# A change to a kernel

A Trainium2 kernel in raw Bass. Each change is traced through the code before it is run; then its result is given, and at the end why.

## The inputs

From the reference program:

~~~python
D_MODEL = 1024
BATCH = 1
SEQ = 256
DEPTH = 2
CHUNK = 64
Q_BLOCK = 128
MLA_HEADS = 8
MLA_NOPE = 64
MLA_ROPE = 32
MLA_V = 64
Q_LORA = 384
KV_LORA = 256
ROPE_THETA = 10000.0
SB_HEADS = 8
SB_DIM = 64
C_HEADS = 16
C_DIM = 64
LEFT_CHUNKS = 8
BAND = (LEFT_CHUNKS + 1) * CHUNK
REL_CLIP = 256
D_FF = -(-8 * D_MODEL // (3 * 256)) * 256
EVEN_IN = Q_LORA + KV_LORA + MLA_ROPE + 3 * SB_HEADS * SB_DIM
MIX_EVEN = MLA_HEADS * MLA_V + SB_HEADS * SB_DIM
MIX_ODD = C_HEADS * C_DIM
N_EVEN = (DEPTH + 1) // 2
N_ODD = DEPTH // 2
RMS_EPS = 1e-6
DEPTH_2 = 1
N_META = 16
D_CONV = D_MODEL
CONV_WIDTH = 31
N_HEADS = 8
HEAD_DIM = 128
N_KV_HEADS = 2
N_IDX_HEADS = 8
IDX_DIM = 64
TOPK_MAX = 256
D_FF_2 = 2816
FFN_CONV_WIDTH = 3
EPS = 1e-6
META_BONUS = 1e30
COLS = (
    2 * D_CONV,
    N_HEADS * HEAD_DIM,
    N_KV_HEADS * HEAD_DIM,
    N_KV_HEADS * HEAD_DIM,
    N_IDX_HEADS * IDX_DIM,
    IDX_DIM,
    N_IDX_HEADS,
    2 * D_MODEL,
)
D_IN_PROJ = sum(COLS)
def setup_inputs(seed=0):
    out = dict(first_inputs(seed))
    for name, value in second_inputs(seed + 1).items():
        if name != "x":
            out[name + "_2"] = value
    return out
def setup_inputs(seed=0):
    import zlib
    import numpy as np
    out = dict(_drawn_inputs(seed))
    spreads = {}
    factors = {'ev_g_cq': 5.797,
     'ev_g_ckv': 4.306,
     'od_rel_bias': 9.857,
     'conv_ln_g_2': 2.795,
     'conv_ln_b_2': 8.0,
     'conv_dw_b_2': 8.0,
     'ffn_dw_b_2': 8.0}
    for name, (base, spread) in spreads.items():
        noise = np.random.default_rng([zlib.crc32(name.encode()), seed]).standard_normal(out[name].shape)
        drawn = base * np.exp(spread * noise) if base else spread * noise
        out[name] = __import__('jax').numpy.asarray(drawn.astype(out[name].dtype))
    for name, factor in factors.items():
        out[name] = (out[name] * factor).astype(out[name].dtype)
    return out
~~~

## The kernel

This version passes the check below. Parts that the changes do not touch are left out, as marked.

~~~python
from contextlib import ExitStack
import numpy as np
import concourse.bass as bass
from concourse import mybir
F32 = mybir.dt.float32
F32R = mybir.dt.float32r
BF16 = mybir.dt.bfloat16
ACT = mybir.ActivationFunctionType
ALU = mybir.AluOpType
AX = mybir.AxisListType.X
P = 128
SEQ, D, META = 256, 1024, 16
T1, T2 = SEQ, SEQ + META
KT = D // P
DFF = 2816
FT = DFF // P
UC = 256
UNIT = KT * UC
AHEAD = 3
EPS = 1e-6
MLA_H, NOPE, ROPE_D, VD = 8, 64, 32, 64
QL, KVL = 384, 256
SB_H, C_H, HD = 8, 16, 64
DH, KVH, IH, ID = 128, 2, 8, 64
TOPK = min(256, T2 // 4)
CONV_W, CHUNK = 31, 64
# ... lines 27 to 34 left out
GAINS = {}
# ... lines 36 to 39 left out
def shape_constants():
# ... lines 41 to 47 left out
    def tables(dim, n):
        half = dim // 2
        inv = np.float32(10000.0) ** (-np.arange(0, dim, 2, dtype=np.float32) / np.float32(dim))
        ang = np.arange(n, dtype=np.float32)[:, None] * inv[None, :].astype(np.float32)
        rows = (np.arange(P) % dim) % half
# ... lines 53 to 59 stand in the diff
        "seen_mask": np.where(k <= q, 0.0, LOWEST),
    }
    for name, dim, n in (("32", 32, T1), ("128", 128, T2), ("64", 64, T2)):
        parts["cos" + name], parts["sin" + name] = tables(dim, n)
    where, at = {}, 0
    for name, a in parts.items():
        where[name] = (at, a.shape[1])
        at += a.shape[1]
    return np.concatenate([a.astype(np.float32) for a in parts.values()], axis=1), where
def wait(eng, sem, value):
    if isinstance(value, int) and value <= 0:
# ... lines 71 to 80 stand in the diff
        self.dmas = dmas or [1] * units
        plan["units"] += units
# ... lines 83 to 89 stand in the diff
        looped = self.turns - self.peel if self.turns - self.peel > 1 else 0
        if looped:
            with eng.Fori(0, looped) as i:
                for k in range(self.body):
                    yield i, k
        for i in range(looped, self.turns):
            for k in range(self.body):
                yield i, k
        for k in range(self.rest):
            yield self.turns, k
    def unit(self, i, k):
        return i * self.body + (self.u0 + k)
    def loaded(self, i, k):
        if isinstance(i, int):
            n = i * self.body + k
            return self.loads0[(self.u0 + k) % 2] + 16 * sum(
# ... lines 106 to 115 stand in the diff
          w_merge_out_2, ffn_norm_g_2, ffn_up_2, ffn_dw_w_2, ffn_dw_b_2, ffn_down_2,
          final_norm_g_2, constants, where, out, debug=None):
    ctx = ExitStack()
    sems = {}
    def sem(name):
        if name not in sems:
            sems[name] = ctx.enter_context(nc.semaphore(name))
        return sems[name]
# ... lines 124 to 126 left out
    w_hi = [sb(f"w_hi{s}", [P, UNIT], F32R) for s in range(4)]
    w_lo = [sb(f"w_lo{s}", [P, UNIT], F32R) for s in range(4)]
    h = sb("h", [P, KT, T2])
    u_hi = sb("u_hi", [P, KT, T2], F32R)
    u_lo = sb("u_lo", [P, KT, T2], F32R)
    work = sb("work", [P, KT, T2])
# ... lines 133 to 140 left out
    def c(name):
        at, n = where[name]
        return const[:, at:at + n]
    ident, wide_ones = c("ident"), c("ones")
    ones = wide_ones[:, 0:P]
# ... lines 146 to 152 left out
    with ExitStack() as s:
        o1 = sb("o1", [P, 2, D], scope=s)
# ... lines 155 to 214 left out
    acc, left, above, equal = (picks[:, n * 416:(n + 1) * 416] for n in range(4))
    sg_flat = sg4[:].rearrange("p a b c -> p (a b c)")
    def dots(n):
        return sg_flat[:, n * 416:(n + 1) * 416]
# ... lines 219 to 235 stand in the diff
    ph_proj = Phase(plan, 8, 8)
    ph_idx = Phase(plan, 1, 1, dmas=[3])
# ... lines 238 to 244 stand in the diff
    landed, count = [], [0, 0]
    for ph in plan["phases"]:
        for n, d in enumerate(ph.dmas):
            count[(ph.u0 + n) % 2] += 16 * d
# ... lines 249 to 251 left out
    pair_read = [sem(f"pair_read{n}") for n in range(4)]
    def pairs_read(eng, ph):
        for n in range(4):
            wait(eng, pair_read[n], ph.used_after[n])
    def split_hi(ph, i, k):
        t = ph.u0 + (i * ph.body if isinstance(i, int) else 0) + k + AHEAD
        if isinstance(i, int) and t >= units:
            return
        turn = 0 if isinstance(i, int) else i
        nc.scalar.wait_ge(raw_landed[t % 2], turn * (8 * ph.body) + landed[t])
        wait(nc.scalar, unit_done, turn * ph.body + (t - 3))
        nc.scalar.activation(w_hi[t % 4][:], raw[t % 2][:], ACT.Copy).then_inc(hi_done, 1)
    def split_lo(ph, i, k):
        t = ph.u0 + (i * ph.body if isinstance(i, int) else 0) + k + AHEAD
        if isinstance(i, int) and t >= units:
            return
        turn = 0 if isinstance(i, int) else i
        nc.vector.wait_ge(hi_done, turn * ph.body + (t + 1))
# ... lines 270 to 286 stand in the diff
        nc.scalar.wait_ge(sem("ln_done"), one + 1)
        nc.scalar.activation(rstd[:, 0:n], log_ms[:, 0:n], ACT.Exp, scale=-0.5)\
            .then_inc(sem("rstd_done"), 1)
        if split is not None:
            for kt in range(nk):
                nc.scalar.wait_ge(sem("un_done"), at + kt + 1)
# ... lines 293 to 304 stand in the diff
                     ("o1", KT), ("ffn1", KT), ("mix2", KT), ("ln", KT), ("o2", KT),
                     ("merge", KT), ("ffn2", KT)):
# ... lines 307 to 313 stand in the diff
            nc.vector.tensor_tensor(split[1](kt), work[:, kt, 0:n], split[0](kt).bitcast(F32),
                                    ALU.subtract).then_inc(sem("xl_done"), 1)
        nc.vector.wait_ge(sem("rstd_done"), one + 1)
        for kt in range(nk):
            dst = work[:, kt, 0:n] if into is None else into(kt)
            nc.vector.scalar_tensor_tensor(out=dst, in0=src(kt), scalar=gains[:, g0 + kt:g0 + kt + 1],
                                           in1=rstd[:, 0:n], op0=ALU.mult, op1=ALU.mult)\
                .then_inc(sem("un_done"), 1)
            if split is not None and kt >= 1:
# ... lines 323 to 330 stand in the diff
        return lambda kt: u_lo[:, kt, 0:n]
    C1, C2, CF = slice(META, T2), slice(0, T2), slice(META - 2, T2)
    NF = T2 - META + 2
    def h_at(cols):
        return lambda kt: h[:, kt, cols]
    def product(out_ap, pairs, start=True, stop=True):
        for n, (a_h, a_l, b_h, b_l) in enumerate(pairs):
            nc.tensor.matmul(out_ap, a_h, b_h, start=start and n == 0, stop=False)
            nc.tensor.matmul(out_ap, a_h, b_l, start=False, stop=False)
            mm = nc.tensor.matmul(out_ap, a_l, b_h, start=False, stop=stop and n == len(pairs) - 1)
        return mm
    def feature_tile(out_ap, s, nk, n, col, xh, xl, x0=0, start=True, stop=True):
        hi, lo = pw(w_hi[s], nk, n), pw(w_lo[s], nk, n)
        return product(out_ap, [(hi[:, kt, col:col + P], lo[:, kt, col:col + P], xh(x0 + kt), xl(x0 + kt))
                                for kt in range(nk)], start, stop)
    def token_tile(out_ap, s, nk, n, cols, xh, xl, x0=0):
        hi, lo = pw(w_hi[s], nk, n), pw(w_lo[s], nk, n)
        return product(out_ap, [(xh(x0 + kt), xl(x0 + kt), hi[:, kt, cols], lo[:, kt, cols])
                                for kt in range(nk)])
    def begin_unit(ph, i, k):
        s = (ph.u0 + k) % 4
        nc.tensor.wait_ge(lo_done, ph.unit(i, k) + 1)
        if k % ph.group == 0:
            wait(nc.tensor, pair_read[ph.pair(k)], ph.used_before(i, k))
        return s, ph.pair(k)
    def by_tokens(ph, i, k):
        s, p = begin_unit(ph, i, k)
        for b in range(2):
# ... lines 359 to 372 stand in the diff
        mm.then_inc(unit_done, 1)
    def pair_ap(p, n):
        return ps[:, 2 * p:2 * p + 2, 0:n]
    ATT = {"mla": 0, "stick": MLA_H, "chunk": MLA_H + SB_H, "dsa": MLA_H + SB_H + C_H}
    class Attention:
        def __init__(self, name, heads, blocks, dv, banks, bufs, o, lag=1):
            self.soft = {"mla": 0, "chunk": MLA_H, "dsa": MLA_H + C_H}.get(name)
            self.base, self.turns, self.blocks, self.dv, self.lag = ATT[name], heads // 4, blocks, dv, lag
            self.heads = heads
            self.s_banks, self.pt_banks, self.o_banks = banks
            self.p, self.pt, self.stat = bufs
            self.o = o
            self.cols, at = [], 0
            for _, _, keys in blocks:
                self.cols.append(at)
                at += sum(n for _, n in keys)
            self.width = at
            self.tcols, small, large = [], 0, 0
            few = any(n < P for _, _, keys in blocks for _, n in keys)
            for _, nq, keys in blocks:
                row = []
                for _, n in keys:
                    if n < P:
                        row.append((0, small))
                        small += nq
                    else:
                        row.append((1 if few else 0, large))
                        large += nq
                self.tcols.append(row)
            self.parts = ([(META, 0, small)] if few else []) + [(P, 1 if few else 0, large)]
        def steps(self, eng):
            looped = self.turns > 2
            for i in range(1 if looped else self.turns):
                for e in range(4):
                    yield i, e
            if looped:
                with eng.Fori(1, self.turns) as i:
                    for e in range(4):
                        yield i, e
# ... lines 412 to 414 left out
        def S(self, e, b):
            _, nq, keys = self.blocks[b]
            return ps[0:nq, self.s_banks[e % len(self.s_banks)],
                      self.cols[b]:self.cols[b] + sum(n for _, n in keys)]
        def P(self, e, b, key=None):
            _, nq, keys = self.blocks[b]
            at = self.cols[b] + (0 if key is None else sum(n for _, n in keys[:key]))
            n = sum(n for _, n in keys) if key is None else keys[key][1]
            return self.p[0:nq, e % 2, at:at + n]
        def pt_ps(self, e, b, key):
            _, nq, keys = self.blocks[b]
            bank, at = self.tcols[b][key]
            return ps[0:keys[key][1], self.pt_banks[e % 2][bank], at:at + nq]
        def PT(self, e, b, key):
            _, nq, keys = self.blocks[b]
# ... lines 430 to 503 left out
        def dve(self, scale, src, before=None):
# ... lines 505 to 538 left out
    def masked_scores(att, e, b, terms, mask):
# ... lines 540 to 542 left out
        _, nq, keys = att.blocks[b]
# ... lines 544 to 546 left out
    def mla_scores(att, i, e, n):
        nc.tensor.wait_ge(sem("pad_done"), n + (att.base + 1))
        for b, (q0, nq, keys) in enumerate(att.blocks):
            end = keys[-1][0] + keys[-1][1]
            mm = masked_scores(att, e, b, [
# ... lines 552 to 554 left out
    def pair_scores(q, kk, mask):
        def scores(att, i, e, n):
            nc.tensor.wait_ge(sem("pad_done"), n + (att.base + 1))
            for b, (q0, nq, keys) in enumerate(att.blocks):
                end = keys[-1][0] + keys[-1][1]
                mm = masked_scores(att, e, b, [(q[:, e, q0:q0 + nq], kk[:, i * 2 + e // 2, 0:end])], mask)
# ... lines 561 to 565 left out
    def rope_pe(rot, tiles, n, first):
        for t, x_ap in enumerate(tiles):
            wait(nc.tensor, sem("rope_done"), first + t - 1)
            nc.tensor.matmul(ps[:, (first + t) % 2, 0:n], rot, x_ap, start=True, stop=True)\
                .then_inc(sem("rot_done"), 1)
    def rope_dve(tiles, cos, sin, n, first, tmp):
        for t, x_ap in enumerate(tiles):
            at = first + t
            nc.vector.wait_ge(sem("rot_done"), at + 1)
            nc.vector.tensor_tensor(tmp[:, at % 2, 0:n], x_ap, cos, ALU.mult).then_inc(sem("rope_cos"), 1)
            nc.vector.wait_ge(sem("rope_cos"), at + 1)
# ... lines 577 to 595 stand in the diff
    def residual_dve(ph, cols, group=1):
        n = cols.stop - cols.start
        for i, k in ph.steps(nc.vector):
            split_lo(ph, i, k)
            if k % group == group - 1:
                p = ph.pair(k)
                j = i * ph.groups + k // group
                nc.vector.wait_ge(unit_done, ph.unit(i, k) + 1)
                hv = h.rearrange("p (j t) n -> p j t n", t=2)[:, j, :, cols]
                nc.vector.tensor_tensor(hv, hv, pair_ap(p, n), ALU.add).then_inc(pair_read[p], 1)
# ... lines 606 to 614 stand in the diff
            j, s, p = i * 2 + k // 2, (k // 2) % 2, ph.pair(k)
            if k % 2 == 0:
                nc.scalar.wait_ge(unit_done, ph.unit(i, k) + 1)
                wait(nc.scalar, pair_read[ph.pair(k + 1)], ph.used_before(i, k + 1))
                nc.scalar.activation(act_g[:, s], pair_ap(p, T1), ACT.Silu).then_inc(pair_read[p], 1)
            else:
                nc.scalar.wait_ge(pair_read[p], ph.used_before(i, k) + 1)
                nc.scalar.activation(paired(a_hi)[:, j], act_a[:, s], ACT.Copy).then_inc(sem("ffn_hi"), 1)
    def ffn_lo(name, j, s):
        nc.vector.wait_ge(sem("ffn_hi"), j + (FFN[name] + 1))
        nc.vector.tensor_tensor(paired(a_lo)[:, j], act_a[:, s], paired(a_hi)[:, j].bitcast(F32), ALU.subtract)\
            .then_inc(sem("ffn_lo"), 1)
    def ffn_dve(name, ph):
        for i, k in ph.steps(nc.vector):
# ... lines 629 to 633 left out
            gate = ph.pair(k - 1)
            nc.vector.wait_ge(pair_read[gate], ph.used_before(i, k - 1) + 1)
            nc.vector.wait_ge(sem("ffn_lo"), j + (FFN[name] + 1))
            nc.vector.tensor_tensor(act_a[:, s], pair_ap(p, T1), act_g[:, s], ALU.mult)\
# ... lines 638 to 650 stand in the diff
                return w[:, (i * per + k) * UC:(i * per + k + 1) * UC].rearrange("(k p) n -> p k n", p=P)
            whole = w.shape[1] // (per * UC)
            return w[:, 0:whole * per * UC].rearrange("(k p) (i m n) -> p k i m n", p=P, m=per, n=UC)[:, :, i, k, :]
        return unit
# ... lines 655 to 657 left out
    def begin_load(ph, i, k):
        wait(nc.sync, lo_done, ph.unit(i, k) - 1)
# ... lines 660 to 662 left out
    def load(ph, i, k, src, nk=KT, n=UC):
        slot, landed_sem = begin_load(ph, i, k)
        nc.sync.dma_start(pw(slot, nk, n), src).then_inc(landed_sem, 16)
    def load_columns(ph, w):
        src = column_units(w, ph.body)
# ... lines 668 to 673 left out
    def load_down(ph, w):
        src = down_units(w)
# ... lines 676 to 679 left out
    def _(sp):
# ... lines 681 to 685 left out
        for k in range(9):
            if k < 2:
                load(ph_in, 0, k, column_units(w[:, 0:2 * UC], 9)(0, k))
            elif k == 2:
                slot, landed_sem = begin_load(ph_in, 0, k)
                v, u = pw(slot, KT, UC), w.rearrange("(k p) n -> p k n", p=P)
                nc.sync.dma_start(v[:, :, 0:P], u[:, :, 2 * UC:rope_col]).then_inc(landed_sem, 16)
                for r in range(4):
                    at = P + r * ROPE_D
                    nc.sync.dma_start(v[:, :, at:at + ROPE_D], u[:, :, rope_col:b_col]).then_inc(landed_sem, 16)
# ... lines 696 to 725 left out
        v, u, at = pw(slot, KT, 2 * ID + IH), w.rearrange("(k p) n -> p k n", p=P), 2 * D + 8 * UC
# ... lines 727 to 780 left out
    def _(act):
        rows = sem("rows_landed")
        for name, src in (("mix", g_mix), ("ffn", g_ffn), ("final", g_final.unsqueeze(0)), ("cq", ev_g_cq),
                          ("ckv", ev_g_ckv), ("mix2", mix_norm_g_2), ("ln_g", conv_ln_g_2),
                          ("ln_b", conv_ln_b_2), ("dw_b", conv_dw_b_2), ("ffn2", ffn_norm_g_2),
                          ("final2", final_norm_g_2.unsqueeze(0))):
# ... lines 787 to 802 left out
        for i, k in ph_in.steps(act):
# ... lines 804 to 806 left out
            src = pair_ap(p, T1)
# ... lines 808 to 820 left out
            a.then_inc(pair_read[p], 1)
        pairs_read(act, ph_in)
        cols = slice(0, T1)
        norm_act("cq", lambda kt: lat[:, kt, :], 3, cols, QL, (lambda kt: lat_hi[:, kt, :],))
        act.wait_ge(sem("xl_done"), split_at["cq"] + 3)
        norm_act("ckv", lambda kt: lat[:, 3 + kt, :], 2, cols, KVL, (lambda kt: lat_hi[:, 3 + kt, :],))
        for i, k in ph_lat.steps(act):
# ... lines 828 to 838 left out
            a.then_inc(pair_read[p], 1)
        mla.act((NOPE + ROPE_D) ** -0.5, mla.S)
        def softplus_log(n, e):
            b0 = n + (stk.base + 1)
            bank = ps[:, stk.s_banks[e], 0:stk.width]
            act.wait_ge(sem("at_scores"), b0)
            wait(act, sem("st_sp"), n - 1)
            nc.scalar.activation(stick[:, e % 2, 0, :], bank, ACT.Abs).then_inc(sem("st_abs"), 1)
# ... lines 847 to 852 left out
        def stick_weights(n, e):
            act.wait_ge(sem("st_t"), n + 1)
            wait(act, sem("at_pt"), n + (stk.base - 1))
            nc.scalar.activation(p1[:, e % 2, 0:stk.width], stick[:, e % 2, 4, :], ACT.Exp).then_inc(sem("at_p"), 1)
        for i, e in stk.steps(act):
            softplus_log(stk.head(i, e), e)
            if (m := stk.head(i, e, 1)) is not None:
                stick_weights(m, (e - 1) % 4)
            if (m := stk.head(i, e, 2)) is not None:
                stk.copies(m, (e - 2) % 4)
        stick_weights(SB_H - 1, 3)
# ... lines 864 to 876 stand in the diff
            act.wait_ge(unit_done, ph_qk.unit(i, k) + 1)
            nc.scalar.activation(paired(qk_c)[:, i * 4 + k], pair_ap(p, T1), ACT.Copy).then_inc(pair_read[p], 1)
        for i, k in ph_v.steps(act):
            split_hi(ph_v, i, k)
            p = ph_v.pair(k)
            act.wait_ge(unit_done, ph_v.unit(i, k) + 1)
# ... lines 883 to 897 stand in the diff
                p = ph_conv.pair(k)
                act.wait_ge(unit_done, ph_conv.unit(i, k) + 1)
                wait(act, pair_read[ph_conv.pair(k + 1)], ph_conv.used_before(i, k + 1))
                nc.scalar.activation(sg4[:, k // 2], pair_ap(p, T2), ACT.Sigmoid).then_inc(pair_read[p], 1)
        for i, k in ph_proj.steps(act):
# ... lines 903 to 914 left out
            a.then_inc(pair_read[p], 1)
        for i, k in ph_idx.steps(act):
# ... lines 917 to 920 left out
            nc.scalar.activation(wi[:, 1:3, :], ps[:, 2 * p + 1, 0:2 * IH].rearrange("p (b n) -> p b n", b=2), ACT.Copy,
                                 scale=IH ** -0.5).then_inc(pair_read[p], 1)
        for i, k in ph_gate.steps(act):
# ... lines 924 to 926 left out
            nc.scalar.activation(paired(gates)[:, i * 4 + k], pair_ap(p, T2), ACT.Sigmoid).then_inc(pair_read[p], 1)
        for kt in range(KT):
            act.wait_ge(sem("ln_centred"), kt + 1)
            nc.scalar.activation(cin[:, kt, 0:T2], work[:, kt, :], ACT.Square).then_inc(sem("ln_sq"), 1)
        act.wait_ge(sem("ln_var"), 1)
        nc.scalar.activation(log_ms[:], ps[:, 6, 0:T2], ACT.Ln, scale=1.0 / D, bias=eps[:]).then_inc(sem("ln_log"), 1)
        act.wait_ge(sem("ln_log"), 1)
        nc.scalar.activation(rstd[:], log_ms[:], ACT.Exp, scale=-0.5).then_inc(sem("ln_rstd"), 1)
        for kt in range(KT):
# ... lines 936 to 940 left out
            nc.scalar.activation(u_hi[:, kt, :], work[:, kt, :], ACT.Copy).then_inc(sem("xh_done"), 1)
        splits_act(ph_pw)
        for n in range(IH):
            act.wait_ge(sem("idx_scored"), n + 1)
            wait(act, sem("idx_acc"), n - 1)
            nc.scalar.activation(dots(n % 2), ps[:, n % 4, 0:416], ACT.Relu, scale=ID ** -0.5)\
                .then_inc(sem("idx_relu"), 1)
        dsa.act(DH ** -0.5, dsa.S)
        turn_act(2 * KT, T2)
        splits_act(ph_wo)
# ... lines 951 to 959 stand in the diff
            act.wait_ge(unit_done, ph_ffn2.unit(i, k) + 1)
            act.wait_ge(sem("f2_mul"), j + 1)
            for t in range(2):
                tile = j * 2 + (t + (k % 2) * FT)
# ... lines 964 to 967 left out
            if k % 2:
                first = ph_ffn2.pair(k - 1)
                act.wait_ge(pair_read[first], ph_ffn2.used_before(i, k - 1) + 1)
# ... lines 971 to 979 stand in the diff
    def _(pe):
        pe.wait_ge(sem("x_landed"), 48)
        for j in range(KT):
            cols = slice(j * P, (j + 1) * P)
            nc.tensor.transpose(ps[:, j, 0:META], meta_rows[:, cols], ident[0:META, 0:META])
            for b in range(2):
                mm = nc.tensor.transpose(ps[:, j, META + b * P:META + (b + 1) * P], x_rows[:, b, cols], ident)
            mm.then_inc(sem("x_turned"), 1)
# ... lines 988 to 993 left out
        for j in range(KT):
            mm = nc.tensor.transpose(ps[:, 3, j * CONV_W:(j + 1) * CONV_W], conv_rows[:, j * P:(j + 1) * P],
                                     ident[0:CONV_W, 0:CONV_W])
        mm.then_inc(sem("rows_turned"), 1)
# ... lines 998 to 1008 stand in the diff
        norm_pe("cq", 3, T1)
        pe.wait_ge(sem("xl_done"), split_at["cq"] + 3)
        norm_pe("ckv", 2, T1)
        operands_ready("ckv", 2)
        lh, ll = (lambda kt: lat_hi[:, kt, :]), (lambda kt: lat_lo[:, kt, :])
        for i, k in ph_lat.steps(pe):
            s, p = begin_unit(ph_lat, i, k)
            if k < 2:
                for t in range(3):
                    dst = ps[:, 2 * p + t % 2, (t // 2) * T1:(t // 2 + 1) * T1]
                    mm = feature_tile(dst, s, 3, 384, t * P, lh, ll)
            elif k == 2:
                for t in range(4):
                    dst = ps[:, 2 * p + t // 2, (t % 2) * T1:(t % 2 + 1) * T1]
                    mm = feature_tile(dst, s, 2, 512, t * P, lh, ll, x0=3)
            else:
                for b in range(2):
                    mm = token_tile(ps[:, 2 * p + b, :], s, 2, 512, slice(0, 512),
                                    lambda kt: lat_hi[:, kt, b * P:(b + 1) * P],
                                    lambda kt: lat_lo[:, kt, b * P:(b + 1) * P], x0=3)
            mm.then_inc(unit_done, 1)
        pairs_read(pe, ph_lat)
        rope_pe(c("rot32"), [q_rope[:, 0, :], q_rope[:, 1, :], k_rope[:]], T1, 0)
        pe.wait_ge(sem("rope_done"), 3)
        mla.pe(mla_scores, head_values(v_a, VD))
# ... lines 1034 to 1071 stand in the diff
                continue
            s, p = begin_unit(ph_proj, i, k)
            for x0, dst in ((META, ps[:, 2 * p, 0:UC]), (META + P, ps[:, 2 * p + 1, 0:UC]), (0, ps[:, 2 * p, UC:2 * UC])):
                mm = token_tile(dst, s, KT, UC, slice(0, UC), lambda kt: u_hi[:, kt, x0:x0 + P],
                                lambda kt: u_lo[:, kt, x0:x0 + P])
            mm.then_inc(unit_done, 1)
        for i, k in ph_idx.steps(pe):
            s, p = begin_unit(ph_idx, i, k)
            feature_tile(ps[:, 2 * p, 0:T2], s, KT, 2 * ID + IH, 0, uh, ul)
            for b, x0 in enumerate((META, META + P)):
                mm = token_tile(ps[:, 2 * p + 1, b * IH:(b + 1) * IH], s, KT, 2 * ID + IH, slice(2 * ID, 2 * ID + IH),
                                lambda kt: u_hi[:, kt, x0:x0 + P], lambda kt: u_lo[:, kt, x0:x0 + P])
            mm.then_inc(unit_done, 1)
# ... lines 1085 to 1087 left out
        for kt in range(KT):
            pe.wait_ge(sem("conv_tap"), CONV_W * (kt + 1))
            mm = nc.tensor.matmul(ps[:, 7, 0:T2], ones, work[:, kt, :], start=kt == 0, stop=kt == KT - 1)
        mm.then_inc(sem("ln_sum"), 1)
        for kt in range(KT):
            pe.wait_ge(sem("ln_sq"), kt + 1)
            mm = nc.tensor.matmul(ps[:, 6, 0:T2], ones, cin[:, kt, 0:T2], start=kt == 0, stop=kt == KT - 1)
        mm.then_inc(sem("ln_var"), 1)
# ... lines 1096 to 1102 left out
        for n in range(IH):
            e = n % 2
            pe.wait_ge(sem("idx_pad"), n + 1)
            wait(pe, sem("idx_relu"), n - 3)
# ... lines 1107 to 1111 left out
        def dsa_scores(att, i, e, n):
            pe.wait_ge(sem("pad_done"), n + (att.base + 1))
            for b, (q0, nq, keys) in enumerate(att.blocks):
# ... lines 1115 to 1117 left out
                mm = nc.tensor.matmul(att.S(e, b), ident_b[0:nq, 0:nq], mask, start=False, stop=True)
# ... lines 1119 to 1121 left out
            return v_d[0:BLOCKS2[b][2][key][1], key, kv * DH:(kv + 1) * DH]
        dsa.pe(dsa_scores, dsa_values)
        pe.wait_ge(sem("at_oev"), dsa.base + 8)
        turn_pe(o4, BLOCKS2, T2)
# ... lines 1126 to 1140 stand in the diff
                mm = nc.tensor.transpose(ps[:, 2 * t + j // 4, (j % 4) * P:(j % 4 + 1) * P],
                                         work[:, j, t * P:(t + 1) * P], ident)
            mm.then_inc(sem("out_turned"), 1)
    @block.vector
    def _(dve):
# ... lines 1146 to 1150 left out
        dve.sem_inc(sem("ffn_lo"), 2)
# ... lines 1152 to 1178 left out
        def softplus_sums(n, e):
# ... lines 1180 to 1182 left out
            wait(dve, sem("st_scan"), n - 1)
# ... lines 1184 to 1187 left out
            for b, (_, _, keys) in enumerate(BLOCKS1):
                lo, hi = stk.cols[b], stk.cols[b] + sum(m for _, m in keys)
# ... lines 1190 to 1211 left out
        residual_dve(ph_down0, C1, group=4)
# ... lines 1213 to 1231 left out
        residual_dve(ph_down1, C1, group=4)
        norm_dve("final", h_at(C1), ("final", 0), KT, T1, into=h_at(C1))
        dve.wait_ge(sem("un_done"), norm_at["final"][1] + KT)
# ... lines 1235 to 1266 left out
        for kt in range(KT):
            nc.vector.tensor_tensor(work[:, kt, :], work[:, kt, :], log_ms[:], ALU.subtract).then_inc(sem("ln_centred"), 1)
        dve.wait_ge(sem("ln_rstd"), 1)
        for kt in range(KT):
            nc.vector.tensor_tensor(work[:, kt, :], work[:, kt, :], rstd[:], ALU.mult).then_inc(sem("ln_scaled"), 1)
        for kt in range(KT):
            dve.wait_ge(sem("xh_done"), split_at["ln"] + kt + 1)
            nc.vector.tensor_tensor(u_lo[:, kt, :], work[:, kt, :], u_hi[:, kt, :].bitcast(F32), ALU.subtract)\
                .then_inc(sem("xl_done"), 1)
        dve.wait_ge(sem("xl_done"), split_at["ln"] + KT)
# ... lines 1277 to 1296 left out
        for lo, hi in ((META, 144), (288, 416)):
# ... lines 1298 to 1312 left out
        for b, lo, hi in spans:
# ... lines 1314 to 1317 left out
        for b, lo, hi in spans:
# ... lines 1319 to 1322 left out
        for b, lo, hi in spans:
# ... lines 1324 to 1328 left out
        for lo, hi in ((META, 144), (288, 416)):
# ... lines 1330 to 1345 left out
        for kt in range(KT):
            dve.wait_ge(sem("xh_done"), split_at["merge"] + kt + 1)
            nc.vector.tensor_tensor(u_lo[:, kt, :], work[:, kt, :], u_hi[:, kt, :].bitcast(F32), ALU.subtract)\
                .then_inc(sem("xl_done"), 1)
# ... lines 1350 to 1369 left out
                dve.wait_ge(sem("ffn_lo"), j + (FFN["ffn2"] + 1))
                nc.vector.tensor_tensor(act_a[:, s], act_g[:, s], cvb[:, s], ALU.mult).then_inc(sem("f2_mul"), 1)
                ffn_lo("ffn2", j, s)
        residual_dve(ph_down2, C1, group=4)
# ... lines 1374 to 1397 left out
~~~

## The check

Each version is built for the chip and then run in the instruction-level simulator with its race detector on. The run must end, and the outputs must be finite and agree with the reference within bounds. A version can fail by a data race, a semaphore race, a deadlock, NaN or inf, wrong values, a read of memory that it has not written, or a refusal by the build. The simulator fills memory that was never written with NaN and refuses most reads of bytes that still belong to an earlier tile. The race detector takes semaphore waits and drains, with what follows from them, as order. Queue order serves between TensorE's matmuls and transposes, except in the row-tile case below; on another engine it does not order a compute instruction's write after an earlier compute instruction's read, whatever the distance. It also counts as data races, when nothing orders them, two engines on one PSUM bank and 32-partition quadrant, reads included; two matmuls from different row tiles of one tiling mode into one bank and quadrant; and two Pool instructions in which different Q7 cores both read or both write the same 16 partitions, the cores being counted from each operand's start partition. A wait on an engine's compute instruction covers its earlier compute instructions. Most reads of SBUF or PSUM bytes last written under another tensor's name are refused, padding included.

## Change 1, to the kernel above

~~~diff
--- before.py
+++ after.py
@@ -53,7 +53,7 @@
         return np.cos(ang).T[rows], np.sin(ang).T[rows]
     q, k = np.arange(P)[:, None], np.arange(P)[None, :]
     parts = {
-        "ident": np.eye(P), "ones": np.ones((P, T2)),
+        "ident": np.eye(P), "ones": np.ones((P, T2)), "zeros": np.zeros((P, T1)),
         "rot32": half_rotation(32), "rot128": half_rotation(128), "rot64": half_rotation(64),
         "chunk_mask": np.where(k // CHUNK <= q // CHUNK, 0.0, NEG),
         "before_mask": np.where(k < q, 0.0, NEG),
@@ -71,10 +71,10 @@
         return
     eng.wait_ge(sem, value)
 class Phase:
-    def __init__(self, plan, units, body, group=1, dmas=None, peel=0):
+    def __init__(self, plan, units, body, group=1, dmas=None, peel=0, pairs=4):
         self.u0, self.units, self.body, self.group = plan["units"], units, body, group
         self.turns, self.rest = divmod(units, body)
-        self.peel = peel
+        self.peel, self.pairs = peel, pairs
         self.loads0 = list(plan["loads"])
         self.groups = body // group
         self.used = list(plan["used"])
@@ -83,7 +83,7 @@
         for n, d in enumerate(self.dmas):
             plan["loads"][(self.u0 + n) % 2] += 16 * d
         for n in range(units // group):
-            plan["used"][n % self.groups % 4] += 1
+            plan["used"][n % self.groups % pairs] += 1
         self.used_after = list(plan["used"])
         plan["phases"].append(self)
     def steps(self, eng):
@@ -106,10 +106,10 @@
                 self.dmas[m] for m in range(n + 1) if (m - n) % 2 == 0)
         return self.loads0[(self.u0 + k) % 2] + i * (16 * self.body // 2) + 16 * (k // 2 + 1)
     def pair(self, k):
-        return k // self.group % self.groups % 4
+        return k // self.group % self.groups % self.pairs
     def used_before(self, i, k):
-        per_turn = max(1, self.groups // 4)
-        return i * per_turn + (self.used[self.pair(k)] + k // self.group % self.groups // 4)
+        per_turn = max(1, self.groups // self.pairs)
+        return i * per_turn + (self.used[self.pair(k)] + k // self.group % self.groups // self.pairs)
 def build(nc, x, ev_w_in, ev_g_cq, ev_w_uq, ev_g_ckv, ev_w_ukv, ev_w_out, od_w_qkv, od_rel_bias,
           od_w_out, g_mix, g_ffn, w_gate, w_up, w_down, g_final, meta_tokens_2, mix_norm_g_2,
           w_in_2, conv_ln_g_2, conv_ln_b_2, conv_dw_w_2, conv_dw_b_2, conv_pw_out_2, attn_w_o_2,
@@ -219,17 +219,19 @@
     def biased_ap(e, b):
         return biased[:, e % 2, chk.cols[b]:chk.cols[b] + (b + 1) * P]
     ps = ctx.enter_context(nc.psum_tensor("ps", [P, 8, 512], F32))
+    def paired(t):
+        return t.rearrange("p (j t) n -> p j t n", t=2)
     def pw(s, nk, n):
         return s[:, 0:nk * n].rearrange("p (k n) -> p k n", k=nk)
     plan = {"units": 0, "loads": [0, 0], "used": [0, 0, 0, 0], "phases": []}
     ph_in = Phase(plan, 9, 9, dmas=[1, 1, 5, 1, 1, 1, 1, 1, 1])
     ph_lat = Phase(plan, 4, 4, dmas=[6, 6, 2, 2])
-    ph_out0 = Phase(plan, 4, 4)
+    ph_out0 = Phase(plan, 4, 4, pairs=3)
     ph_ffn0 = Phase(plan, 2 * DFF // UC, 4)
     ph_down0 = Phase(plan, 16, 8, group=4)
     ph_qk = Phase(plan, 8, 4)
     ph_v = Phase(plan, 4, 4)
-    ph_out1 = Phase(plan, 4, 4)
+    ph_out1 = Phase(plan, 4, 4, pairs=3)
     ph_ffn1 = Phase(plan, 2 * DFF // UC, 4)
     ph_down1 = Phase(plan, 16, 8, group=4)
     ph_conv = Phase(plan, 8, 4)
@@ -238,7 +240,7 @@
     ph_gate = Phase(plan, 8, 4)
     ph_pw = Phase(plan, 4, 4)
     ph_wo = Phase(plan, 4, 4)
-    ph_merge = Phase(plan, 4, 4)
+    ph_merge = Phase(plan, 4, 4, pairs=3)
     ph_ffn2 = Phase(plan, 2 * DFF // UC, 4)
     ph_down2 = Phase(plan, 16, 8, group=4, peel=1)
     units = plan["units"]
@@ -270,17 +272,23 @@
         nc.vector.tensor_tensor(w_lo[t % 4][:], raw[t % 2][:], w_hi[t % 4][:].bitcast(F32),
                                 ALU.subtract).then_inc(lo_done, 1)
     prologue = Phase({"units": -AHEAD, "loads": [0, 0], "used": [0] * 4, "phases": []}, AHEAD, AHEAD)
-    norm_at, norm_n = {}, [0, 0]
-    for name, nk in (("mix0", KT), ("cq", 3), ("ckv", 2), ("ffn0", KT), ("mix1", KT), ("ffn1", KT),
-                     ("final", KT), ("mix2", KT), ("ffn2", KT), ("final2", KT)):
+    norm_at, norm_n = {}, [0, 0, 0]
+    for name, nk, nsq in (("mix0", KT, KT), ("cq", 3, 3), ("ckv", 2, 2), ("ffn0", KT, 4), ("mix1", KT, 4),
+                          ("ffn1", KT, 4), ("final", KT, 4), ("mix2", KT, KT), ("ffn2", KT, 4), ("final2", KT, 4)):
         norm_at[name] = tuple(norm_n)
         norm_n[0] += 1
         norm_n[1] += nk
+        norm_n[2] += nsq
+    def square(src, kt, n):
+        nc.scalar.activation(work[:, kt, 0:n], src, ACT.Square).then_inc(sem("sq_done"), 1)
     def norm_act(name, src, nk, cols, dim, split=None):
-        one, at = norm_at[name]
         n = cols.stop - cols.start
         for kt in range(nk):
-            nc.scalar.activation(work[:, kt, 0:n], src(kt), ACT.Square).then_inc(sem("sq_done"), 1)
+            square(src(kt), kt, n)
+        norm_finish_act(name, nk, cols, dim, split)
+    def norm_finish_act(name, nk, cols, dim, split=None):
+        one, at, _ = norm_at[name]
+        n = cols.stop - cols.start
         nc.scalar.wait_ge(sem("ss_done"), one + 1)
         nc.scalar.activation(log_ms[:, 0:n], ps[:, 7, 0:n], ACT.Ln, scale=1.0 / dim,
                              bias=eps[:]).then_inc(sem("ln_done"), 1)
@@ -293,12 +301,19 @@
                 nc.scalar.activation(split[0](kt), work[:, kt, 0:n], ACT.Copy)\
                     .then_inc(sem("xh_done"), 1)
     def norm_pe(name, nk, n):
-        one, at = norm_at[name]
+        at = norm_at[name][2]
         for kt in range(nk):
             nc.tensor.wait_ge(sem("sq_done"), at + kt + 1)
             mm = nc.tensor.matmul(ps[:, 7, 0:n], ones, work[:, kt, 0:n], start=kt == 0,
                                   stop=kt == nk - 1)
         mm.then_inc(sem("ss_done"), 1)
+    def square_sum(name, j, n, start=False, stop=False):
+        nc.tensor.wait_ge(sem("sq_done"), j + (norm_at[name][2] + 1))
+        for t in range(2):
+            mm = nc.tensor.matmul(ps[:, 7, 0:n], ones, paired(work)[:, j, t, 0:n], start=start and t == 0,
+                                  stop=stop and t == 1)
+        if stop:
+            mm.then_inc(sem("ss_done"), 1)
     xh_total, xl_total = [0], [0]
     split_at = {}
     for name, nk in (("mix0", KT), ("cq", 3), ("ckv", 2), ("o0", KT), ("ffn0", KT), ("mix1", KT),
@@ -307,7 +322,7 @@
         split_at[name] = xl_total[0]
         xl_total[0] += nk
     def norm_dve(name, src, gain, nk, n, split=None, into=None):
-        one, at = norm_at[name]
+        one = norm_at[name][0]
         g0 = GAINS[gain[0]][0] + gain[1]
         def lo(kt):
             nc.vector.wait_ge(sem("xh_done"), split_at[name] + kt + 1)
@@ -323,8 +338,6 @@
                 lo(kt - 1)
         if split is not None:
             lo(nk - 1)
-    def norm_split_act(name, src, nk, cols, dim, hi):
-        norm_act(name, src, nk, cols, dim, split=(hi,))
     def u_h(n):
         return lambda kt: u_hi[:, kt, 0:n]
     def u_l(n):
@@ -359,14 +372,26 @@
             mm = token_tile(ps[:, 2 * p + b, 0:UC], s, KT, UC, slice(0, UC),
                             lambda kt: u_hi[:, kt, b * P:(b + 1) * P], lambda kt: u_lo[:, kt, b * P:(b + 1) * P])
         mm.then_inc(unit_done, 1)
-    def two_tiles(ph, i, k, n, xh, xl):
+    def two_tiles(ph, i, k, n, xh, xl, ready=None):
         s, p = begin_unit(ph, i, k)
-        for t in range(2):
-            mm = feature_tile(ps[:, 2 * p + t, 0:n], s, KT, UC, t * P, xh, xl)
+        outs = [ps[:, 2 * p + t, 0:n] for t in range(2)]
+        if ready is None:
+            for t in range(2):
+                mm = feature_tile(outs[t], s, KT, UC, t * P, xh, xl)
+        else:
+            hi, lo = pw(w_hi[s], KT, UC), pw(w_lo[s], KT, UC)
+            for kt in range(KT):
+                nc.tensor.wait_ge(sem("xl_done"), split_at[ready] + kt + 1)
+                for t in range(2):
+                    cols = slice(t * P, (t + 1) * P)
+                    mm = product(outs[t], [(hi[:, kt, cols], lo[:, kt, cols], xh(kt), xl(kt))],
+                                 kt == 0, kt == KT - 1)
         mm.then_inc(unit_done, 1)
-    def down_unit(ph, i, k):
+    def down_unit(name, ph, i, k):
         s, p = begin_unit(ph, i, k)
         k0, nk = DOWN_KT[k % 4]
+        if k < 4:
+            nc.tensor.wait_ge(sem("ffn_lo"), 2 + FFN[name] + (k0 + nk + 1) // 2)
         for t in range(2):
             mm = feature_tile(ps[:, 2 * p + t, 0:T1], s, nk, UC, t * P, lambda kt: a_hi[:, kt, :],
                               lambda kt: a_lo[:, kt, :], x0=k0, start=k % 4 == 0, stop=k % 4 == 3)
@@ -577,19 +602,21 @@
             nc.vector.tensor_tensor(x_ap, ps[:, at % 2, 0:n], sin, ALU.mult).then_inc(sem("rope_sin"), 1)
             nc.vector.wait_ge(sem("rope_sin"), at + 1)
             nc.vector.tensor_tensor(x_ap, x_ap, tmp[:, at % 2, 0:n], ALU.add).then_inc(sem("rope_done"), 1)
+    def turned_ap(j, n):
+        return ps[:, 4 + j // 2, (j % 2) * n:(j % 2 + 1) * n] if 2 * n <= 512 else ps[:, j, 0:n]
     def turn_pe(o, blocks, n):
         for j in range(KT):
             for b, (q0, nq, _) in enumerate(blocks):
-                mm = nc.tensor.transpose(ps[:, j, q0:q0 + nq], o[0:nq, b, j * P:(j + 1) * P], ident[0:nq, 0:nq])
+                mm = nc.tensor.transpose(turned_ap(j, n)[:, q0:q0 + nq], o[0:nq, b, j * P:(j + 1) * P], ident[0:nq, 0:nq])
             mm.then_inc(sem("turned"), 1)
     def turn_act(first, n):
         for j in range(KT):
             nc.scalar.wait_ge(sem("turned"), first + j + 1)
-            nc.scalar.activation(u_hi[:, j, 0:n], ps[:, j, 0:n], ACT.Copy).then_inc(sem("xh_done"), 1)
+            nc.scalar.activation(u_hi[:, j, 0:n], turned_ap(j, n), ACT.Copy).then_inc(sem("xh_done"), 1)
     def turn_dve(name, n):
         for j in range(KT):
             nc.vector.wait_ge(sem("xh_done"), split_at[name] + j + 1)
-            nc.vector.tensor_tensor(u_lo[:, j, 0:n], ps[:, j, 0:n], u_hi[:, j, 0:n].bitcast(F32), ALU.subtract)\
+            nc.vector.tensor_tensor(u_lo[:, j, 0:n], turned_ap(j, n), u_hi[:, j, 0:n].bitcast(F32), ALU.subtract)\
                 .then_inc(sem("xl_done"), 1)
     def operands_ready(name, nk=KT):
         nc.tensor.wait_ge(sem("xl_done"), split_at[name] + nk)
@@ -606,9 +633,22 @@
     def splits_act(ph):
         for i, k in ph.steps(nc.scalar):
             split_hi(ph, i, k)
+    def residual_act(ph, cols, group=1):
+        n = cols.stop - cols.start
+        for i, k in ph.steps(nc.scalar):
+            split_hi(ph, i, k)
+            if k % group == group - 1:
+                j = i * ph.groups + k // group
+                nc.scalar.wait_ge(pair_read[ph.pair(k)], ph.used_before(i, k) + 1)
+                nc.scalar.activation(paired(work)[:, j, :, 0:n], paired(h)[:, j, :, cols], ACT.Square)\
+                    .then_inc(sem("sq_done"), 1)
+    def residual_pe(ph, n, split, norm, norm_n):
+        for i, k in ph.steps(nc.tensor):
+            two_tiles(ph, i, k, n, u_h(n), u_l(n), split if k == 0 else None)
+            if k:
+                square_sum(norm, k - 1, norm_n, start=k == 1)
+        square_sum(norm, 3, norm_n, stop=True)
     FFN = {"ffn0": 0, "ffn1": FT // 2, "ffn2": FT}
-    def paired(t):
-        return t.rearrange("p (j t) n -> p j t n", t=2)
     def ffn_act(name, ph):
         for i, k in ph.steps(nc.scalar):
             split_hi(ph, i, k)
@@ -638,13 +678,17 @@
                 .then_inc(pair_read[p], 1)
             ffn_lo(name, j, s)
     def ffn_pe(ph, n, name):
-        operands_ready(name)
         for i, k in ph.steps(nc.tensor):
-            two_tiles(ph, i, k, n, u_h(n), u_l(n))
-    def down_pe(name, ph):
-        nc.tensor.wait_ge(sem("ffn_lo"), 2 + FFN[name] + FT // 2)
+            two_tiles(ph, i, k, n, u_h(n), u_l(n), name if k == 0 else None)
+    def down_pe(name, ph, norm):
+        wait(nc.tensor, pair_read[3], ph.used_after[3])
+        nc.tensor.matmul(ps[:, 7, 0:T1], ones, c("zeros"), start=True, stop=False)
         for i, k in ph.steps(nc.tensor):
-            down_unit(ph, i, k)
+            down_unit(name, ph, i, k)
+            if k == 5:
+                square_sum(norm, i * 2, T1)
+        square_sum(norm, 1, T1)
+        square_sum(norm, 3, T1, stop=True)
     def column_units(w, per):
         def unit(i, k):
             if isinstance(i, int):
@@ -864,13 +908,12 @@
         stk.copies(SB_H - 2, 2)
         stk.copies(SB_H - 1, 3)
         turn_act(0, T1)
-        splits_act(ph_out0)
-        pairs_read(act, ph_out0)
-        norm_act("ffn0", h_at(C1), KT, C1, D, (u_h(T1),))
+        residual_act(ph_out0, C1)
+        norm_finish_act("ffn0", KT, C1, D, (u_h(T1),))
         ffn_act("ffn0", ph_ffn0)
-        splits_act(ph_down0)
-        pairs_read(act, ph_down0)
-        norm_act("mix1", h_at(C1), KT, C1, D, (u_h(T1),))
+        act.preload_act_table_set("natural_log_exp_and_others")
+        residual_act(ph_down0, C1, group=4)
+        norm_finish_act("mix1", KT, C1, D, (u_h(T1),))
         for i, k in ph_qk.steps(act):
             split_hi(ph_qk, i, k)
             p = ph_qk.pair(k)
@@ -883,15 +926,16 @@
             nc.scalar.activation(v_c[:, :, k * UC:(k + 1) * UC], pair_ap(p, UC), ACT.Copy).then_inc(pair_read[p], 1)
         chk.act(1.0, lambda e, b: biased_ap(e, b))
         turn_act(KT, T1)
-        splits_act(ph_out1)
-        pairs_read(act, ph_out1)
-        norm_act("ffn1", h_at(C1), KT, C1, D, (u_h(T1),))
+        residual_act(ph_out1, C1)
+        norm_finish_act("ffn1", KT, C1, D, (u_h(T1),))
         ffn_act("ffn1", ph_ffn1)
-        splits_act(ph_down1)
-        pairs_read(act, ph_down1)
-        norm_act("final", h_at(C1), KT, C1, D)
-        act.wait_ge(sem("un_done"), norm_at["final"][1] + KT)
-        norm_act("mix2", h_at(C2), KT, C2, D, (u_h(T2),))
+        act.preload_act_table_set("natural_log_exp_and_others")
+        residual_act(ph_down1, C1, group=4)
+        norm_finish_act("final", KT, C1, D)
+        for kt in range(KT):
+            act.wait_ge(sem("un_done"), norm_at["final"][1] + kt + 1)
+            square(h[:, kt, :], kt, T2)
+        norm_finish_act("mix2", KT, C2, D, (u_h(T2),))
         for i, k in ph_conv.steps(act):
             split_hi(ph_conv, i, k)
             if k % 2 == 0:
@@ -951,9 +995,8 @@
         act.wait_ge(sem("wo_added"), 4)
         for kt in range(KT):
             nc.scalar.activation(u_hi[:, kt, :], work[:, kt, :], ACT.Copy).then_inc(sem("xh_done"), 1)
-        splits_act(ph_merge)
-        pairs_read(act, ph_merge)
-        norm_act("ffn2", h_at(CF), KT, CF, D, (u_h(NF),))
+        residual_act(ph_merge, CF)
+        norm_finish_act("ffn2", KT, CF, D, (u_h(NF),))
         for i, k in ph_ffn2.steps(act):
             split_hi(ph_ffn2, i, k)
             j, s, p = i * 2 + k // 2, (k // 2) % 2, ph_ffn2.pair(k)
@@ -971,9 +1014,9 @@
                 nc.scalar.activation(act_g[:, s], cva[:, s], ACT.Silu).then_inc(sem("f2_silu"), 1)
                 act.wait_ge(sem("f2_mul"), j + 3)
                 nc.scalar.activation(paired(a_hi)[:, j], act_a[:, s], ACT.Copy).then_inc(sem("ffn_hi"), 1)
-        splits_act(ph_down2)
-        pairs_read(act, ph_down2)
-        norm_act("final2", h_at(C1), KT, C1, D)
+        act.preload_act_table_set("natural_log_exp_and_others")
+        residual_act(ph_down2, C1, group=4)
+        norm_finish_act("final2", KT, C1, D)
         act.wait_ge(sem("out_turned"), 1)
         nc.scalar.activation(out_rows[:, 0, :], ps[:, 0:2, :], ACT.Copy).then_inc(sem("out_copied0"), 1)
     @block.tensor
@@ -998,11 +1041,10 @@
         pe.wait_ge(sem("consts_ready"), 1)
         norm_pe("mix0", KT, T1)
         pe.wait_ge(sem("gains_ready"), 1)
-        operands_ready("mix0")
         uh, ul = u_h(T1), u_l(T1)
         for i, k in ph_in.steps(pe):
             if k < 7:
-                two_tiles(ph_in, i, k, T1, uh, ul)
+                two_tiles(ph_in, i, k, T1, uh, ul, "mix0" if k == 0 else None)
             else:
                 by_tokens(ph_in, i, k)
         pairs_read(pe, ph_in)
@@ -1034,38 +1076,25 @@
         stk.pe(pair_scores(q_pad, k_b, before_b), head_values(v_b, HD))
         pe.wait_ge(sem("at_oev"), MLA_H + SB_H)
         turn_pe(o1, BLOCKS1, T1)
-        operands_ready("o0")
-        for i, k in ph_out0.steps(pe):
-            two_tiles(ph_out0, i, k, T1, uh, ul)
-        pairs_read(pe, ph_out0)
-        norm_pe("ffn0", KT, T1)
+        residual_pe(ph_out0, T1, "o0", "ffn0", T1)
         ffn_pe(ph_ffn0, T1, "ffn0")
-        down_pe("ffn0", ph_down0)
-        pairs_read(pe, ph_down0)
-        norm_pe("mix1", KT, T1)
-        operands_ready("mix1")
+        down_pe("ffn0", ph_down0, "mix1")
         for i, k in ph_qk.steps(pe):
-            two_tiles(ph_qk, i, k, T1, uh, ul)
+            two_tiles(ph_qk, i, k, T1, uh, ul, "mix1" if k == 0 else None)
         for i, k in ph_v.steps(pe):
             by_tokens(ph_v, i, k)
         pairs_read(pe, ph_v)
         chk.pe(pair_scores(q_pad_c, k_c, chunk_b), head_values(v_c, HD))
         pe.wait_ge(sem("at_oev"), chk.base + C_H)
         turn_pe(o3, BLOCKS1, T1)
-        operands_ready("o1")
-        for i, k in ph_out1.steps(pe):
-            two_tiles(ph_out1, i, k, T1, uh, ul)
-        pairs_read(pe, ph_out1)
-        norm_pe("ffn1", KT, T1)
+        residual_pe(ph_out1, T1, "o1", "ffn1", T1)
         ffn_pe(ph_ffn1, T1, "ffn1")
-        down_pe("ffn1", ph_down1)
-        pairs_read(pe, ph_down1)
-        norm_pe("final", KT, T1)
+        down_pe("ffn1", ph_down1, "final")
+        pe.wait_ge(sem("rstd_done"), norm_at["final"][0] + 1)
         norm_pe("mix2", KT, T2)
-        operands_ready("mix2")
         uh, ul = u_h(T2), u_l(T2)
         for i, k in ph_conv.steps(pe):
-            two_tiles(ph_conv, i, k, T2, uh, ul)
+            two_tiles(ph_conv, i, k, T2, uh, ul, "mix2" if k == 0 else None)
         for i, k in ph_proj.steps(pe):
             if k != 5:
                 two_tiles(ph_proj, i, k, T2, uh, ul)
@@ -1126,15 +1155,9 @@
         operands_ready("o2")
         for i, k in ph_wo.steps(pe):
             two_tiles(ph_wo, i, k, T2, uh, ul)
-        operands_ready("merge")
-        for i, k in ph_merge.steps(pe):
-            two_tiles(ph_merge, i, k, T2, uh, ul)
-        pairs_read(pe, ph_merge)
-        norm_pe("ffn2", KT, NF)
+        residual_pe(ph_merge, T2, "merge", "ffn2", NF)
         ffn_pe(ph_ffn2, NF, "ffn2")
-        down_pe("ffn2", ph_down2)
-        pairs_read(pe, ph_down2)
-        norm_pe("final2", KT, T1)
+        down_pe("ffn2", ph_down2, "final2")
         pe.wait_ge(sem("un_done"), norm_at["final2"][1] + KT)
         for t in range(2):
             for j in range(KT):
~~~

### Trace

1. Hunks in order.
- Constants: `"zeros"` [128, 256] added; later offsets come from `where`.
- `Phase`: `pairs` drives `used`, `pair`, `used_before`.
- `paired` moved up. `ph_out0`, `ph_out1`, `ph_merge` get `pairs=3`.
- `norm_at`: third count for `sq_done`. `norm_act` split into `square` and `norm_finish_act`.
- `square_sum`: two matmuls into `ps[:, 7]` from `work`. `norm_split_act` removed.
- `two_tiles`: `ready` path, one `xl_done` wait per kt. `down_unit`: `ffn_lo` wait for `k < 4`.
- `turned_ap`: for n = 256 the turn goes to banks 4 to 7.
- `residual_act` (`h` to `work`, `sq_done`), `residual_pe`, `ffn_pe`, `down_pe` (zero matmul into bank 7).
- ScalarE blocks: `pairs_read` dropped, table preloads, per-kt squares for mix2.
- TensorE blocks: `operands_ready`, `pairs_read` and `norm_pe` replaced; `rstd_done` wait before mix2.

2. `pairs=3`. Units 0..3 take pairs 0, 1, 2, 0. `used_before(0,3)` is `used[0] + 3 // 3`, so unit 3 waits for the add of unit 0. `plan["used"]` rises by 2, 1, 1, 0, matching the increments of `residual_dve`. Banks 6 and 7 carry no unit in these phases.

3. `sq_done`. Offsets: 0, 8, 11, 13, 17, 21, 25, 29, 37, 41. `residual_act` gives 4 per phase (out: k = 0..3; down: k = 3, 7 over two turns). `square_sum("ffn0", j)` waits for 14..17, met by squares 0..3. The counts agree.

4. `turned_ap`, n = 256. Tiles j = 2m and 2m+1 share bank 4+m, columns 0:256 and 256:512. Before the change each j had its own bank. All 128 partitions are touched by each access.
- TensorE: `turn_pe` has no wait between tiles. It issues the transposes of j = 0 into bank 4, increments `turned`, then issues those of j = 1 into bank 4.
- ScalarE: `nc.scalar.wait_ge(sem("turned"), first + j + 1)`. For j = 0, first = 0, the value is 1, then it reads `ps[:, 4, 0:256]`.
Does anything order that read against the j = 1 transposes into `ps[:, 4, 256:512]`? The wait for 1 covers only the transposes of j = 0. The j = 1 transposes carry no wait on `xh_done`; the only TensorE wait is `pe.wait_ge(sem("at_oev"), MLA_H + SB_H)`, before the loop. The Trainium skill, "PSUM — Partial Sum Buffer", states that two engines on one bank and quadrant collide even at disjoint columns, and that guards go by bank, not by address. TensorE's write and ScalarE's read are unordered on bank 4. The same holds for j = 2/3, 4/5, 6/7.

5. Second pair on those banks. `turn_dve` for j = 0 waits `xh_done >= split_at["o0"] + 1` = 8+3+2+1 = 14 and reads `ps[:, 4, 0:256]`. ScalarE's j = 1 copy waits only `turned >= 2` and reads `ps[:, 4, 256:512]`. ScalarE never waits on `xl_done` here, so two readers meet on bank 4; the check counts reads. `turn_pe(o3, ...)` repeats both conflicts. For `o4`, 2 × 272 > 512 keeps one bank per tile.

6. `residual_pe` after the turn. Unit 0 waits `xl_done` per kt up to kt = 7 and writes banks 0, 1, away from the turn's banks. Unit 2 (banks 4, 5) and the first `square_sum` (bank 7) come after the wait for `split_at + 8`, which covers VectorE's reads and, through `xh_done`, ScalarE's. Accumulation groups in `two_tiles` interleave across two different banks, `start` at kt = 0 for each. Closed.

7. Squares into `work`. `residual_act` waits `pair_read[p] >= used_before + 1`, the add that wrote `h`. In `ph_merge` VectorE earlier reads `work` for `u_lo`; unit 0 waits for all eight `xl_done`, the add waits `unit_done`, the square waits the add. For down0, the `lo(kt)` reads of ffn0's norm precede the first ffn unit's last wait. `norm_dve` rewrites `work` after `rstd_done`, which follows `ss_done` on the last matmul. ffn2 squares columns `CF`, 258 wide, equal to `NF`.

8. `norm_finish_act` reads bank 7, then the next unit 0 writes banks 0, 1. Unit 3 writes bank 7 only after unit 0's `xl_done` waits, which follow `rstd_done`. For mix2 the new `pe.wait_ge(sem("rstd_done"), ...)` closes the rewrite of bank 7.

9. `down_pe`. Groups = 2, so pairs 0 and 1 only; bank 7 is free. `ph.used_after[3]` equals the ffn phase's count, so the zero matmul follows the last read of pair 3. It has `start=True`, writes 256 zero columns, and sets their bits. Sums: turn 0, k = 5 takes j = 0; turn 1 takes j = 2; then 1 and 3. Waits: offset+1, +3, +2, +4. Square 2 needs turn 1, k = 3 finished, which TensorE has issued before k = 5; `split_hi` at that point waits `unit_done >= t - 3`, a unit already issued. No cycle. `ones` and `zeros` are fp32 slices of `const`, as legal as the existing `ones` matmul; `const` grows by 1 KiB per partition, and the total cannot be formed from the printed lines.

10. `down_unit`'s wait. `ffn_lo` starts at 2; the count for tile pair m done is `2 + FFN + m + 1`. Unit k reads tiles below k0+nk, needing ceil((k0+nk)/2) pairs, which is `(k0 + nk + 1) // 2`. The last gives (22+1)//2 = 11 = `FT // 2`, the old value. `DOWN_KT` is left out.

11. Removed `pairs_read`. On TensorE, `begin_unit` waits per pair. After down1, `norm_pe("mix2")` touches only bank 7. After down2, the output transposes wait `un_done`, after VectorE's adds, via `rstd_done` and square 3. Per-kt mix2 squares read `h[:, kt, :]` after `un_done` for kt; lines 1235 to 1266, which follow on VectorE, are left out. `preload_act_table_set`: the Trainium skill does not say; the set name matches one holding exp and ln.

12. Weighing. Counts, accumulation flags and wait chains close in steps 2, 3 and 6 to 11. Steps 4 and 5 show unordered accesses by two engines to one PSUM bank and quadrant, missing on every schedule because no wait links them. The first met is the turn of `o1`: ScalarE's read of bank 4 for j = 0 against TensorE's j = 1 transposes, then ScalarE against VectorE. The forecast is a data race of the PSUM bank kind.

Verdict before the run: it fails with a data race (chance of passing: 5 in 100).

### Result

The version failed with a data race.

~~~text
PsumBankConflict: PSUM bank conflict (core 0): Activation READ(ps) and the earlier PE WRITE(ps) both use PSUM bank 4, partitions 0-31, and nothing orders them: the earlier instruction is PE instruction #753 and engine Activation is only synchronized with PE instructions through #751.
Prior Instruction I-3560 :  PE Matmult out=[dt.float32@ps_set+2432:[[4096, 128], [1, 128]]] in=[dt.float32@const_set:[[3024, 128], [1, 128]], dt.float32@o1_set+1152:[[2048, 128], [1, 128]]] start_tensor_calc=True stop_tensor_calc=True is_transpose=True tile_size=(128, 128) tile_position=(0, 0)  update:S[turned]++1
Current Instruction I-1243 : ACT Activation wait:S[turned]>=1 out=[dt.float32r@u_hi_set:[[2176, 128], [1, 256]]] in=[dt.float32@ps_set+2048:[[4096, 128], [1, 256]], 0, 1, 0] func=ActivationFunctionType.Copy  update:S[xh_done]++1
~~~

## Trying a fix

Step 4 found it: instruction I-1243 reads bank 4 for tile 0 after `turned` 1, while PE #753 is tile 1's transpose at offset 2432. Step 5 adds VectorE. One bank per live tile is needed, with `xl_done` before reuse, banks 0 and 1 left to unit 0.

~~~diff
--- before.py
+++ after.py
@@ -604,7 +604,9 @@
             nc.vector.tensor_tensor(x_ap, x_ap, tmp[:, at % 2, 0:n], ALU.add).then_inc(sem("rope_done"), 1)
     def turned_ap(j, n):
-        return ps[:, 4 + j // 2, (j % 2) * n:(j % 2 + 1) * n] if 2 * n <= 512 else ps[:, j, 0:n]
-    def turn_pe(o, blocks, n):
+        return ps[:, 2 + j % 6, 0:n] if 2 * n <= 512 else ps[:, j, 0:n]
+    def turn_pe(o, blocks, n, name=None):
         for j in range(KT):
+            if name is not None and j >= 6:
+                nc.tensor.wait_ge(sem("xl_done"), split_at[name] + j - 5)
             for b, (q0, nq, _) in enumerate(blocks):
                 mm = nc.tensor.transpose(turned_ap(j, n)[:, q0:q0 + nq], o[0:nq, b, j * P:(j + 1) * P], ident[0:nq, 0:nq])
@@ -1076,5 +1078,5 @@
         stk.pe(pair_scores(q_pad, k_b, before_b), head_values(v_b, HD))
         pe.wait_ge(sem("at_oev"), MLA_H + SB_H)
-        turn_pe(o1, BLOCKS1, T1)
+        turn_pe(o1, BLOCKS1, T1, "o0")
         residual_pe(ph_out0, T1, "o0", "ffn0", T1)
         ffn_pe(ph_ffn0, T1, "ffn0")
@@ -1087,5 +1089,5 @@
         chk.pe(pair_scores(q_pad_c, k_c, chunk_b), head_values(v_c, HD))
         pe.wait_ge(sem("at_oev"), chk.base + C_H)
-        turn_pe(o3, BLOCKS1, T1)
+        turn_pe(o3, BLOCKS1, T1, "o1")
         residual_pe(ph_out1, T1, "o1", "ffn1", T1)
         ffn_pe(ph_ffn1, T1, "ffn1")
~~~

Tiles 0 to 5 take banks 2 to 7 alone; tiles 6 and 7 reuse banks 2 and 3 after the VectorE reads of tiles 0 and 1, which follow the ScalarE reads. Those waits need only earlier transposes, so no cycle arises. Unit 0 keeps banks 0 and 1, and unit 1 follows all eight `xl_done`. The main risk is a second fault, in the early squares into `work` or around left-out lines. Chance of passing: 75 in 100.

The patched version passed the check.

The run confirms that the reported conflict is gone and that the patched version passes whole; it was not run on a chip. The patch cures the fault. One bank per live tile was one cure and not, as the try says, needed: waits that order the engines' accesses to a shared bank would also serve. It gives up the change's packing of tiles two to a bank and its use of banks 4 to 7 only, and the transposes of tiles 6 and 7 now wait for VectorE. The turn still leaves banks 0 and 1 to unit 0. The calls for `o1` and `o3` were not tested apart.

## Why change 1 failed

The rule comes from the message and from the Trainium skill, "PSUM — Partial Sum Buffer": two engines on one bank and quadrant collide even at disjoint columns. The same page gives status 1004 and wrong read data on a chip when they overlap in time (not run here). Before the change `ps[:, j, 0:n]` gave each tile its own bank, which made the per-tile wait enough.

The trace in hindsight. The forecast was right, and step 4 decided it. The second fault of step 5, ScalarE and VectorE both reading bank 4, was not reported; the patched version lacks it, since a bank's next tile is transposed only after VectorE has read the one before. Steps 9 to 11 rested partly on left-out lines (SBUF total, `DOWN_KT`, VectorE's work after the final norm) and left `preload_act_table_set` open. The build accepted the preload and the larger `const`, and the patched version, which differs only in the turn, settles those doubts for the simulator.

To carry over. When a change packs several tiles into one PSUM bank, check that each engine's access is ordered, one way or the other, against every access of the other engines to the same bank and 32-partition quadrant, reads included; a wait for one tile's count does not cover a later tile in that bank.
